# A change to a kernel

A Trainium2 kernel in raw Bass. Each change is traced through the code before it is run; then its result is given, and at the end why.

## The inputs

From the reference program:

~~~python
D_MODEL = 1024
BATCH = 1
SEQ = 128
DEPTH = 2
DEC_BATCH = 1
DEC_SEQ = 256
PAST_LEN = 128
GRID_W = 64
N_EVEN = (DEPTH + 1) // 2
N_ODD = DEPTH // 2
RMS_EPS = 1e-6
NEG_INF = -1e30
SSD_INNER = D_MODEL
SSD_HEADDIM = 64
SSD_HEADS = SSD_INNER // SSD_HEADDIM
SSD_GROUPS = 2
SSD_STATE = 128
SSD_CONV = 5
SSD_CHUNK = 128
SSD_XBC = SSD_INNER + 2 * SSD_GROUPS * SSD_STATE
HY_CH = D_MODEL
HY_ORDER = 2
HY_SHORT = 3
HY_BANDS = 16
HY_FEAT = 1 + 2 * HY_BANDS
HY_HID = 64
HY_MIN_DECAY = abs(math.log(1e-2) / 1.5)
HY_MAX_DECAY = abs(math.log(1e-2) / 0.3)
EVEN_IN = SSD_INNER + SSD_XBC + SSD_HEADS + 3 * HY_CH
EVEN_OUT = SSD_INNER + HY_CH
HEAD_DIM = 64
NA_HEADS = D_MODEL // 128
NA_WIDTH = NA_HEADS * HEAD_DIM
NA_WIN_R = 8
NA_WIN_C = 16
NA_QCB = 16
NA_KCB = NA_QCB + NA_WIN_C
MLA_HEADS = D_MODEL // 128
MLA_Q_RANK = D_MODEL // 4
MLA_KV_RANK = D_MODEL // 8
MLA_NOPE = 64
MLA_ROPE = 32
MLA_V = 64
MLA_QK = MLA_NOPE + MLA_ROPE
ROPE_FREQS = MLA_ROPE // 4
MOE_GROUPS = 4
~~~

The reference program's inputs, by name, type and shape:

~~~text
x_prompt: float32 [1, 128, 1024]
x_sample: float32 [1, 256, 1024]
state_ssd: float32 [1, 1, 2, 16, 64, 128]
cache_na_k: float32 [1, 1, 8, 128, 64]
cache_na_v: float32 [1, 1, 8, 128, 64]
cache_mla_ckv: float32 [1, 1, 128, 128]
cache_mla_krope: float32 [1, 1, 128, 32]
c: float32 [1, 1024]
c_ctx: float32 [1024]
w_ada: float32 [2, 1024, 6144]
b_ada: float32 [2, 6144]
norm_mix: float32 [2, 1024]
norm_ffn: float32 [2, 1024]
norm_final: float32 [1024]
ev_w_in: float32 [1, 1024, 5648]
ev_conv_w: float32 [1, 5, 1536]
ev_conv_b: float32 [1, 1536]
ssd_A_log: float32 [1, 2, 16]
ssd_dt_bias: float32 [1, 2, 16]
ssd_d: float32 [1, 16]
ssd_norm: float32 [1, 1024]
hy_conv_w: float32 [1, 3, 3072]
hy_conv_b: float32 [1, 3072]
hy_w1: float32 [1, 33, 64]
hy_b1: float32 [1, 64]
hy_w2: float32 [1, 64, 64]
hy_b2: float32 [1, 64]
hy_w3: float32 [1, 64, 4096]
hy_freq: float32 [1, 2, 64]
hy_bias: float32 [1, 2, 1024]
ev_w_out: float32 [1, 2048, 1024]
od_w_in: float32 [1, 1024, 1952]
mla_q_norm: float32 [1, 256]
mla_w_uq: float32 [1, 256, 768]
mla_kv_norm: float32 [1, 128]
mla_w_ukv: float32 [1, 128, 1024]
na_rel_bias: float32 [1, 8, 15, 31]
od_w_out: float32 [1, 1024, 1024]
moe_w_gr: float32 [2, 1024, 4]
moe_b_gr: float32 [2, 4]
moe_w_er: float32 [2, 1024, 32]
moe_b_er: float32 [2, 32]
moe_w_gate: float32 [2, 32, 1024, 256]
moe_w_up: float32 [2, 32, 1024, 256]
moe_w_down: float32 [2, 32, 256, 1024]
~~~

## The kernel

This version passes the check below. Parts that the changes do not touch are left out, as marked.

~~~python
from contextlib import ExitStack
import math
import numpy as np
import concourse.bass as bass
from concourse import mybir
F32 = mybir.dt.float32
I32 = mybir.dt.int32
BF16 = mybir.dt.bfloat16
ALU = mybir.AluOpType
ACT = mybir.ActivationFunctionType
AX_X = mybir.AxisListType.X
P = 128
D = 1024
KD = D // P
LP, LS = 128, 256
T = LP + LS
NT = T // P
SEGS = ((0, LP), (LP, T))
EPS = 1e-6
HEADS, HDIM, STATE, GROUPS = 16, 64, 128, 2
# ... lines 21 to 24 left out
HY_TAPS, HY_HID, HY_FEAT, HY_BANDS = 3, 64, 33, 16
COL_XBC, COL_DT, COL_HY = D, D + XBC, D + XBC + HEADS
AH, AD = 8, 64
GRID_W, WIN_R, WIN_C = 64, 8, 16
ROPE = 32
QK = AD + ROPE
# ... lines 31 to 47 left out
ADA_AFTER = {("xbc", 3): (0, 4), ("xbc", 7): (0, 6), ("xbc", 11): (0, 8), ("z", 3): (0, 10),
             ("hy", 0, 3): (1, 0), ("hy", 0, 7): (1, 2), ("hy", 1, 3): (1, 4), ("hy", 1, 7): (1, 6, 8), ("hy", 2, 3): (1, 10)}
def stream_plan():
    first = [("ada", 0, 0), ("ada", 0, 2)]
    for kind in [("xbc",)] * 3 + [("z",)] * 2 + [("hy", q) for q in range(3) for _ in range(2)]:
        block = kind + (sum(x[:-1] == kind for x in first),)
        first.append(block)
        if block == ("xbc", 0):
            first += [("ada", 0, 1), ("ada", 0, 3)]
        l, *bs = ADA_AFTER.get(kind + (4 * block[-1] + 3,), (0,))
        for b in bs:
            first += [("ada", l, b), ("ada", l, b + 1)]
    first += [("wout", b) for b in range(4)]
    second = [("od", b) for b in (3, 0, 1, 2)] + [("odout", b) for b in range(2)]
    return first, second
FIRST, SECOND = stream_plan()
LOADS = FIRST + SECOND
LOAD_AT = {n: k for k, n in enumerate(LOADS)}
SSD_NEXT = LOAD_AT[("hy", 0, 0)] + NSLOT - 1
# ... lines 67 to 69 left out
HY_LENT = (len(FIRST) - 5) % NSLOT
OUT_BANK = (6, 0, 1, 4, 5, 2, 3, 7)
FILTERS_AFTER = ("hy", 2, 5)
LAST_UTK, LAST_SPEC_S, LAST_INV = ("utk", *HYO[-1], 1), ("inv", *HYO[-1], 0, 0), ("inv", *HYO[-1], 1, 1)
assert len(FIRST) % NSLOT == 3 and len(SECOND) % NSLOT == 0 and 3 * PAIRS % NSLOT == 0
TURNS = [(kind, i, g) for kind in ("na", "ml") for g in range(AH // 2) for i in ("p", 0, 1)]
QUADS = [(t, q) for t in range(NT) for q in range(4)]
ADA_BANK = 7
STATE_AFTER = {-1: 0, 0: 1, 1: 2, 2: 3}
FILL_BANK = (ADA_BANK, ADA_BANK - 1)
# ... lines 80 to 86 stand in the diff
    def job(name, by, block=None, bank=None):
        j.append((name, by, block, bank))
    def ada(l, b):
        for i in range(2):
            job(("adaw", l, b + i), "act" if (l, b + i) in ADA_ENDS else "none", ("ada", l, b + i), ADA_BANK)
        if (l, b + 1) in ADA_ENDS:
            job(("ada", l, b + 1), "dve")
    def ada_after(name):
        l, *bs = ADA_AFTER.get(name, (0,))
        for b in bs:
            ada(l, b)
# ... lines 98 to 112 stand in the diff
    job(("dt",), "dve")
    for c in range(KD):
        job(("z", c), "act", ("z", c // 4) if c % 4 == 3 else None)
        ada_after(("z", c))
        if c >= Z_SCAN:
            t = c - Z_SCAN
            if t < NT:
                for half in range(2):
                    job(("xtk", t, half), "act")
                job(("btk", t), "act")
            elif t == NT:
# ... lines 124 to 161 left out
        for t, bank in ((0, 6), (2, 7), (1, 6)):
# ... lines 163 to 260 left out
PLAN = bank_plan()
JOB = {n: i for i, (n, _, _, _) in enumerate(PLAN)}
assert len(JOB) == len(PLAN)
TAKER = [by for _, by, _, _ in PLAN]
# ... lines 265 to 268 left out
def bank_order():
    at, held, banks, prior = 7, {}, [], []
    for i, (_, _, _, bank) in enumerate(PLAN):
# ... lines 272 to 281 left out
ROWS = [[("c_ctx", 8), ("c", 8), ("norm_mix", 16), ("norm_ffn", 16), ("norm_final", 8), ("ssd_norm", 8),
         ("mla_q_norm", 2), ("mla_kv_norm", 1), ("ev_conv_b", 12), ("hy_conv_b", 24)],
        [("b_ada", 96)], [("hy_conv_w", 72)], [("ev_conv_w", 60)]]
PAR = {}
for i, tile in enumerate(ROWS):
    at = 0
# ... lines 288 to 290 left out
NROWS = [sum(n for _, n in tile) for tile in ROWS]
# ... lines 292 to 294 left out
NCST = 6 * P
def host_constants():
    i = np.arange(P)
    row, col = i[:, None], i[None, :]
    cst = np.concatenate([row == col, row > col, row <= col, row < col, row >= col,
# ... lines 300 to 314 left out
        both = [(np.cos(x) + np.sin(x), np.cos(x) - np.sin(x))
                for x in ((a + 0.5) * (f0 + 0.5) * math.pi / n for f0 in (even, odd))]
# ... lines 317 to 347 left out
    pick = (i[:, None] % 32 == np.arange(24)[None]).astype(np.float32)
# ... lines 349 to 351 left out
def build_kernel(nc, A, K, outs):
    with ExitStack() as ctx:
        sems = {}
        def S(name):
            if name not in sems:
                sems[name] = ctx.enter_context(nc.semaphore(name))
            return sems[name]
# ... lines 359 to 362 left out
        hT = sb("hT", [P, KD, T])
        cst = sb("cst", [P, NCST])
        par = sb("par", [P, 4 * P + KD])
        mod = sb("mod", [P, 2, 48, 2])
        gmod = sb("gmod", [P, 4, KD, 2])
# ... lines 368 to 371 left out
        sgn, eps = small[:, -5:-4], small[:, -4:-3]
        counti = sb("counti", [P, 1], I32)
        ar = sb("arena", [P, 19744])
        psum = ctx.enter_context(nc.psum_tensor("bank", [P, 8, 512], F32))
# ... lines 376 to 378 left out
        outs_d = [nc.dram_tensor("expert_rows%d" % l, (2 * T, D), F32).ap() for l in range(2)]
        ident = cst[:, C_ID:C_ID + P]
        after, upto = cst[:, C_GT:C_GT + P], cst[:, C_LE:C_LE + P]
        before, since = cst[:, C_LT:C_LT + P], cst[:, C_GE:C_GE + P]
# ... lines 383 to 392 left out
        prow = area(16000, 4, P)
        d2 = area(16512, 2)
        d8 = area(16514, P)
        conds = (area(18944, KD, 54), area(13848, KD, 54))
        pick = scr[:, 512:536]
        ada_rows = rstdw[:, :]
        lgT = (rstdw[:, 0:P], rstdw[:, P:2 * P])
        xn = {w: area(8192 if w == "mix0" else 14336, NT, D) for w in ("mix0", "ffn0", "mix1", "ffn1")}
# ... lines 401 to 403 left out
        spare = scr[:, 511:512]
# ... lines 405 to 496 left out
        oT = hT
# ... lines 498 to 502 left out
        onehots = [area(at, NT, T // 2).bitcast(BF16) for at in (3072, 3968)]
# ... lines 504 to 517 left out
        scati = area(18432, 96).bitcast(I32)
        late = area(2048, SLOT)
        idxc = scr[:, 608:612].bitcast(I32)
        ysw = scr[:, 612:618]
        SQ_N = [("ssd", KD), ("q", 2), ("kv", 1)]
        def sq_base(which):
            return sum(n for i, (w, n) in enumerate(SQ_N) if i < [x for x, _ in SQ_N].index(which))
        NORMS = ["mix0", "ffn0", "mix1", "ffn1", "final"]
        MOD_AT = {"mix0": (0, 0), "ffn0": (0, 24), "mix1": (1, 0), "ffn1": (1, 24)}
        def cols(t):
            return slice(t * P, (t + 1) * P)
# ... lines 529 to 543 stand in the diff
            def __init__(self, eng, name):
                self.eng, self.sem, self.n = eng, S(name), 0
            def __call__(self, ins):
                self.n += 1
                ins.then_inc(self.sem, 1)
                self.eng.wait_ge(self.sem, self.n)
        def slot(k):
            return ring[:, (k % NSLOT) * SLOT:(k % NSLOT + 1) * SLOT]
        def block_source(b):
            if b[0] == "ada":
                return A["w_ada"][b[1], :, b[2] * 512:(b[2] + 1) * 512].rearrange("(k p) n -> p k n", p=P)
            if b[0] == "z":
                return A["ev_w_in"][0, :, b[1] * 512:(b[1] + 1) * 512].rearrange("(k p) n -> p k n", p=P)
            if b[0] == "xbc":
                return A["ev_w_in"][0, :, COL_XBC + b[1] * 512:COL_XBC + (b[1] + 1) * 512].rearrange("(k p) n -> p k n", p=P)
            if b[0] == "hy":
                c0 = COL_HY + b[1] * D + b[2] * 512
                return A["ev_w_in"][0, :, c0:c0 + 512].rearrange("(k p) n -> p k n", p=P)
            if b[0] == "wout":
                return A["ev_w_out"][0, b[1] * 512:(b[1] + 1) * 512, :].rearrange("(k p) n -> p k n", p=P)
            if b[0] == "od":
                w = 512 if b[1] < 3 else 416
                return A["od_w_in"][0, :, b[1] * 512:b[1] * 512 + w].rearrange("(k p) n -> p k n", p=P)
            return A["od_w_out"][0, :, b[1] * 512:(b[1] + 1) * 512].rearrange("(k p) n -> p k n", p=P)
        def block_view(b):
            s = slot(LOAD_AT[b])
            if b == ("od", 3):
                return s[:, 0:8 * 416].rearrange("p (k n) -> p k n", k=8)
            return s.rearrange("p (k n) -> p k n", k=4 if b[0] == "wout" else 8)
# ... lines 573 to 576 left out
        def expert_full(eng, l, n, b, part):
            sem, k = expert_sem(l, place_of(n, part, b), part), len(PLACES[part])
            if isinstance(n, int):
                eng.wait_ge(sem, 16 * sum(place_of(m, part, m % 2) == place_of(n, part, b) for m in range(n + 1)))
            else:
                eng.wait_ge(sem, 8 * n + 16 * (PLACES[part].count(b) + 1) - 8 * (k + b))
        def trips(eng, l):
            eng.wait_ge(S("trips%d" % l), 1)
# ... lines 585 to 587 left out
        def _(sp):
            for t in range(NT):
                src = A["x_prompt"][0] if t == 0 else A["x_sample"][0, (t - 1) * P:t * P, :]
                sp.dma_start(xR[:, t, :], src).then_inc(S("x_in"), 16)
            def static_load(k, first_after_experts):
                s = k % NSLOT
                if k == len(FIRST) - 1:
                    sp.wait_ge(done, JOB[LAST_SPEC_S] + 1)
                elif k == SSD_NEXT:
                    sp.wait_ge(done, JOB[("y", NT - 1, 3)] + 1)
                elif k >= NSLOT and not first_after_experts:
                    sp.wait_ge(done, LAST_USE[LOADS[k - NSLOT]] + 1)
                sp.dma_start(block_view(LOADS[k]), block_source(LOADS[k])).then_inc(S("full%d" % s), 16)
            def expert_source(l, pair, part):
                name = ("moe_w_gate", "moe_w_up", "moe_w_down")[part]
                src = A[name][l].rearrange("(q e) (p k) n -> q p e (k n)", e=2, p=P)
# ... lines 604 to 606 left out
            def ahead_load(l, part):
                if part == 2:
                    sp.wait_ge(done, JOB[("xn", "ffn%d" % l, NT - 1, 1)] + 1)
                elif l == 0:
                    sp.wait_ge(done, JOB[LAST_UTK if part == 0 else LAST_INV] + 1)
                else:
                    sp.wait_ge(done, JOB[LAST_MIXED] + 1)
                    sp.wait_ge(S("cache_out"), 64)
                sp.dma_start(halves(ahead[part]), expert_source(l, AHEAD, part)).then_inc(expert_sem(l, 2, part), 16)
            def first_load(l, m, part):
                s = 3 * m + part
                last = max(k for k in range(len(FIRST) if l == 0 else len(LOADS)) if k % NSLOT == s)
                if l == 0 and s == HY_SLOTS[0]:
                    sp.wait_ge(done, JOB[LAST_SPEC_S] + 1)
                elif l == 0 and s == HY_LENT:
                    sp.wait_ge(done, JOB[LAST_INV] + 1)
                elif l == 1 and s >= 3:
                    sp.wait_ge(done, JOB[(("vm", 3), LAST_SCORES_NA, LAST_MIXED)[s - 3]] + 1)
                elif LAST_USE[LOADS[last]] is None:
                    sp.wait_ge(S("wout_used"), LOADS[last][1] + 1)
                else:
                    sp.wait_ge(done, LAST_USE[LOADS[last]] + 1)
                sp.dma_start(halves(expert_place(m, part)), expert_source(l, m, part)).then_inc(expert_sem(l, m, part), 16)
            def late_load(l):
                sp.wait_ge(S("rows_out"), 16 * NT * (l + 1))
                sp.wait_ge(S("stores"), l + 1)
                sp.wait_ge(S("gather%d_0" % l), 16)
                sp.wait_ge(S("gather%d_1" % l), 16)
                sp.dma_start(halves(late), expert_source(l, 3, 0)).then_inc(expert_sem(l, 3, 0), 16)
            def next_load(l, used, n, b, pair, part):
                place = place_of(n, part, b)
                sp.wait_ge(S(("g_done%d", "gu_done%d", "down_done%d")[part] % l), used + 1)
                sp.dma_start(halves(expert_place(place, part)), expert_source(l, pair, part)).then_inc(expert_sem(l, place, part), 16)
            def expert_loads(l):
                if l == 0:
                    ahead_load(l, 0)
                    first_load(l, 1, 0)
                    static_load(n1 - 1, False)
# ... lines 645 to 665 left out
                r = trips(sp, l)
                with sp.Fori(4, r - 1) as i:
# ... lines 668 to 670 left out
                            next_load(l, m, m + 2, b, (m + 2) % PAIRS, part)
                        next_load(l, m - 1, m + 1, 1 - b, (m + 1) % PAIRS, 2)
                next_load(l, 2 * r - 3, 2 * r - 1, 1, PAIRS - 1, 2)
                return r
            def row_loads(l, r):
                for b in range(2):
                    sp.wait_ge(S("stored%d_%d" % (l, b)), 16 * r)
                src = outs_d[l].rearrange("(c t p) n -> t p c n", c=2, p=P)
                for h in range(2):
                    sp.dma_start(yg[0][:, :, wide(h)], src[0][:, :, wide(h)]).then_inc(S("yg0%d" % h), 16)
# ... lines 681 to 691 stand in the diff
                s = k % NSLOT
                gone = 2 * r - (1 if s < 3 else 0)
                sp.wait_ge(S("down_done0") if s % 3 == 2 else S("gu_done0"), gone)
                sp.wait_ge(S("yg%d" % (NT - 1)), 16)
                static_load(k, True)
            r = expert_loads(1)
            row_loads(1, r)
        @block.tensor
        def _(pe):
            state = {"i": 0}
            def open_bank(*name):
                i = state["i"]
                assert PLAN[i][0] == name, (PLAN[i][0], name)
                state["i"] += 1
                if PRIOR[i] is not None:
                    took(pe, *PLAN[PRIOR[i]][0])
                return banks[BANK[i]]
            def mm(out, lhsT, rhs, start, stop_):
                return nc.tensor.matmul(out, lhsT, rhs, start=start, stop=stop_, skip_group_check=True)
            def tr(out, in_):
                n = in_.shape[0]
                return nc.tensor.transpose(out, in_, ident[0:n, 0:n])
            def arrived(b):
                k = LOAD_AT[b]
                pe.wait_ge(S("full%d" % (k % NSLOT)), 16 * (k // NSLOT + 1))
# ... lines 717 to 721 left out
            def ada(l, b0):
                for b in (b0, b0 + 1):
                    ps = open_bank("adaw", l, b)
                    first = ADA_ENDS[min(e for e in ADA_ENDS if e >= (l, b))]
                    at = 22 - 2 * (b - first)
                    arrived(("ada", l, b))
                    if (l, b) == (1, 0):
                        pe.wait_ge(S("silc"), 2)
                    w = block_view(("ada", l, b))
                    for k in range(KD):
                        g = k % 4
                        last = nc.tensor.matmul(ps[32 * g:32 * g + 32, :], conds[l][:, k, at:at + 32],
                                                w[:, k, :], start=b == first and k < 4, stop=(l, b) in ADA_ENDS and k >= 4,
                                                tile_position=(0, 32 * g), skip_group_check=True)
                    last.then_inc(done, 1)
                if (l, b0 + 1) in ADA_ENDS:
                    n = 2 * (b0 + 2 - ADA_ENDS[(l, b0 + 1)])
                    ps = open_bank("ada", l, b0 + 1)
                    took(pe, "adaw", l, b0 + 1)
                    for m in range(4):
                        last = mm(ps[:, n * m:n * m + n], ada_rows[:, m * P:(m + 1) * P], pick[:, 0:n], True, True)
                    last.then_inc(done, 1)
            def ada_after(*name):
                l, *bs = ADA_AFTER.get(name, (0,))
                for b in bs:
                    ada(l, b)
            def sum_squares(which, src, n):
                ps = open_bank("ss", which)
                for k in range(n):
                    pe.wait_ge(S("sq"), sq_base(which) + k + 1)
                    last = mm(ps[:, 0:T], ones, src[:, k, :], k == 0, k == n - 1)
                last.then_inc(done, 1)
            def scaled(which, t):
                for h in range(2):
                    ps = open_bank("xn", which, t, h)
                    pe.wait_ge(S("xn%d" % h), NT * NORMS.index(which) + t + 1)
                    for c in range(4):
                        last = tr(ps[:, cols(c)], xn[which][:, t, cols(4 * h + c)])
                    last.then_inc(done, 1)
# ... lines 761 to 817 stand in the diff
                ada_after("xbc", c)
            for c in range(4, KX):
                if c % 4 == 0:
                    arrived(("xbc", c // 4))
                project(("xbc", c), block_view(("xbc", c // 4)), c % 4 * P, hT)
                ada_after("xbc", c)
            ps = open_bank("dt")
            pe.wait_ge(S("dtin"), 16 * 3)
            for t in range(NT):
                for k in range(KD):
                    last = mm(ps[:, t * HEADS:(t + 1) * HEADS], hT[:, k, t * P:(t + 1) * P], wdtt[:, k, :], k == 0, k == KD - 1)
            last.then_inc(done, 1)
            def token_tiles(t):
                for half in range(2):
                    ps = open_bank("xtk", t, half)
                    for c in range(4):
                        last = tr(ps[:, c * P:(c + 1) * P], xbcT[:, half * 4 + c, t * P:(t + 1) * P])
                    last.then_inc(done, 1)
                ps = open_bank("btk", t)
                for g in range(2):
                    last = tr(ps[:, g * P:(g + 1) * P], xbcT[:, KD + g, t * P:(t + 1) * P])
                last.then_inc(done, 1)
            for c in range(KD):
                if c % 4 == 0:
                    arrived(("z", c // 4))
                project(("z", c), block_view(("z", c // 4)), c % 4 * P, hT)
                ada_after("z", c)
                if c == Z_SCAN:
                    pe.wait_ge(S("xbc"), KX)
                if Z_SCAN <= c < Z_SCAN + NT:
                    token_tiles(c - Z_SCAN)
                elif c == Z_SCAN + NT:
# ... lines 850 to 947 left out
            def tokens(b, o):
                src = u0T if o == 0 else p1T
# ... lines 950 to 960 left out
            def filters(turn, b, o):
                for i, (s, x, t) in enumerate(HY_FILTERS):
                    ps = open_bank("PQ", b, o, s, x, t)
                    mm(ps[:, :], (hsP, hsQ)[x][:, cols(s + t)], w3s[:, b, o, :], True, True).then_inc(done, 1)
# ... lines 965 to 1102 left out
            def logits(l, t):
                ps = open_bank("lg", l, t)
                took(pe, "rt", l, t)
                tr(ps[:, 0:NG + E], lgT[t % 2][0:NG + E, :]).then_inc(done, 1)
# ... lines 1107 to 1258 left out
            tr(ps[0:QK, P:2 * P], kr96).then_inc(done, 1)
# ... lines 1260 to 1262 left out
            tr(ps[:, P:P + QK], latT[0:QK, 3, 0:P]).then_inc(done, 1)
# ... lines 1264 to 1320 left out
            def turned(n):
                nk = 1 if TURNS[n][1] == "p" else 3
                pe.wait_ge(S("prob"), n + 1)
                for a in range(2):
                    ps = open_bank("turned", n, a)
                    for j in range(nk):
                        last = tr(ps[:, j * P:(j + 1) * P], prob[n % 3][:, a, j * P:(j + 1) * P])
# ... lines 1328 to 1344 left out
                if n + 2 < len(TURNS):
                    scores(n + 2)
                if 0 <= n < len(TURNS):
                    turned(n)
                if n >= 1:
                    mixed(n - 1)
            took(pe, *LAST_MIXED)
            second_outward()
            last_norm(1)
            moe(1)
# ... lines 1355 to 1361 stand in the diff
                    src = A[name]
                    if len(src.shape) == 1:
                        src = src.rearrange("(r p) -> r p", p=P)
                    elif len(src.shape) == 2:
# ... lines 1366 to 1373 stand in the diff
            squared = [0]
            def squares(t, h):
                A_(unread, xR[:, t, wide(h)], ACT.Square, scale=D ** -0.5, accum_out=nsum[:, t, h:h + 1]).then_inc(S("xsq"), 1)
                squared[0] += 1
                act.wait_ge(S("xsq"), squared[0])
                if h == 0:
                    A_(nsum[:, t, 0:1], nsum[:, t, 0:1], ACT.Identity, bias=eps[:, 0:1]).then_inc(S("xsq"), 1)
                    squared[0] += 1
                else:
                    act.wait_ge(S("xsq"), squared[0])
                    A_(nrs[:, t:t + 1], nsum[:, t, 0:1], ACT.Sqrt, bias=nsum[:, t, 1:2]).then_inc(S("xrt"), 1)
            def scale(which, t):
                act.wait_ge(S("xrs"), NT * NORMS.index(which) + t + 1)
                A_(xn[which][:, t, 0:512], xR[:, t, 0:512], ACT.Copy, scale=nrs[:, t:t + 1]).then_inc(S("xn0"), 1)
            def take_logits(l, t):
                full(act, "rt", l, t)
                A_(lgT[t % 2][0:NG + E, :], bank("rt", l, t)[0:NG + E, 0:P], ACT.Copy).then_inc(taken["act"], 1)
            def take_scaled(which, t):
# ... lines 1392 to 1394 left out
                full(act, "xn", which, t, 0)
                for c in range(4):
                    last = A_(hT[:, c, cols(t)], bank("xn", which, t, 0)[:, cols(c)], ACT.Identity, scale=gmod[:, i, c, v:v + 1],
                              bias=mod[:, l, chunk0 + c, v:v + 1])
                last.then_inc(taken["act"], 1)
            def ada(l, b0):
                if (l, b0 + 1) in ADA_ENDS:
                    full(act, "adaw", l, b0 + 1)
                    if l == 1:
                        act.wait_ge(S("yn"), KD)
                    A_(ada_rows, bank("adaw", l, b0 + 1)[:, :], ACT.Copy).then_inc(taken["act"], 1)
            def ada_after(*name):
                l, *bs = ADA_AFTER.get(name, (0,))
                for b in bs:
                    ada(l, b)
            def conditions(l):
# ... lines 1411 to 1418 stand in the diff
                if t:
                    scale("mix0", t - 1)
# ... lines 1421 to 1444 stand in the diff
                        act.wait_ge(S("conv"), c - 1)
                    full(act, "xbc", c)
                    ps = bank("xbc", c)
                    A_(cpad[:, c % 2, PAD:PAD + LP], ps[:, 0:LP], ACT.Copy)
                    A_(cpad[:, c % 2, 2 * PAD + LP:2 * PAD + T], ps[:, LP:T], ACT.Copy).then_inc(taken["act"], 1)
                    ada_after("xbc", c)
                if c:
                    act.wait_ge(S("conv"), c)
                    A_(xbcT[:, c - 1, 0:LP], cacc[:, (c - 1) % 2, 0:LP], ACT.Silu)
                    A_(xbcT[:, c - 1, LP:T], cacc[:, (c - 1) % 2, LP + PAD:T + PAD], ACT.Silu).then_inc(S("xbc"), 1)
# ... lines 1455 to 1460 left out
            def ramps(n):
                t, q = QUADS[n]
                for d, (dst, m) in enumerate(((rfs[n % 2], upto), (rbs[n % 2], since))):
                    for j in range(4):
                        last = A_(dst[:, j, :], m, ACT.Copy, scale=dta[:, t, d, 4 * q + j:4 * q + j + 1])
                    last.then_inc(S("rfb"), 1)
            act.wait_ge(S("dta"), 1)
            act.wait_ge(S("xbc"), KX)
            for c in range(KD):
# ... lines 1470 to 1472 left out
                if Z_SCAN <= c < Z_SCAN + NT:
                    t = c - Z_SCAN
                    for half in range(2):
                        full(act, "xtk", t, half)
                        A_(xtok[:, t, half * 512:(half + 1) * 512], bank("xtk", t, half)[:, :], ACT.Copy).then_inc(taken["act"], 1)
                    full(act, "btk", t)
                    A_(btok[:, t, :], bank("btk", t)[:, 0:2 * STATE], ACT.Copy).then_inc(taken["act"], 1)
                    if t == 0:
                        ramps(0)
                elif c == Z_SCAN + NT:
# ... lines 1483 to 1488 left out
            def take_state(d):
                for g in range(2):
                    full(act, "st0", d, g)
                    stout = stouts[2 * d + g]
                    A_(stout, bank("st0", d, g)[:, :].rearrange("p (c n) -> p c n", c=4), ACT.Copy).then_inc(taken["act"], 1)
# ... lines 1494 to 1496 left out
                if d == 0:
                    for i in range(2):
                        for g in range(2):
                            full(act, "sinit", i, g)
                            A_(sent[:, 3 * i, g * 512:(g + 1) * 512], bank("sinit", i, g)[:, :], ACT.Copy).then_inc(taken["act"], 1)
# ... lines 1502 to 1513 left out
            def pad_chunk(c):
# ... lines 1515 to 1517 left out
                A_(hpad[:, c % 2, 2 + LP:2 + T], ps[:, LP:T], ACT.Copy).then_inc(taken["act"], 1)
# ... lines 1519 to 1522 left out
            def take_filters(turn, b, o):
                for s, x, t in HY_FILTERS:
                    full(act, "PQ", b, o, s, x, t)
                    A_(filt(turn, s, x, t), bank("PQ", b, o, s, x, t)[:, :], ACT.Copy).then_inc(taken["act"], 1)
            act.wait_ge(S("const"), 2)
            conditions(1)
            for c in range(3 * KD):
# ... lines 1530 to 1532 left out
                if ("hy", c // KD, c % KD) in F_AFTER:
# ... lines 1534 to 1536 left out
                    src = farg[0:HY_HID, :] if i == 0 else farg
                    A_(dst, src, ACT.Sin).then_inc(S("fsin"), 1)
# ... lines 1539 to 1542 left out
                if (c // KD, c % KD) == GATES_AFTER:
                    for l in range(2):
                        full(act, "gr", l)
                        A_(gstage[0:KD, l, :], bank("gr", l)[0:KD, :], ACT.Copy).then_inc(taken["act"], 1)
# ... lines 1547 to 1551 left out
            for turn, (b, o) in enumerate(HYO):
                for t in (0, 2, 1):
                    full(act, "utk", b, o, t)
                    A_(ut[:, t, :], bank("utk", b, o, t)[:, :], ACT.Copy).then_inc(taken["act"], 1)
# ... lines 1556 to 1560 left out
                A_(him[0], bank("H", b, o, 1)[:, :], ACT.Copy).then_inc(taken["act"], 1)
# ... lines 1562 to 1564 left out
                A_(gsin, bank("G", b, o, 2)[:, :], ACT.Copy).then_inc(taken["act"], 1)
            def moe(l):
# ... lines 1567 to 1581 left out
                for t in range(NT):
                    if t == 1:
                        take_logits(l, 2)
                    for h in range(2):
                        full(act, "htk", l, t, h)
                        A_(htok[:, t, wide(h)], bank("htk", l, t, h)[:, :], ACT.Copy).then_inc(taken["act"], 1)
                    took(act, "htk", l, t, 1)
                    act.dma_start(rows_d[l][cols(t), :], htok[:, t, :]).then_inc(S("rows_out"), 16)
# ... lines 1590 to 1597 left out
                def take_rows(n, b):
                    act.wait_ge(s["x_ps"], n + 1)
                    A_(xsT[:, 0:512], banks[0][:, :], ACT.Copy).then_inc(s["x_act"], 1)
# ... lines 1601 to 1605 left out
                def take_hidden(n, b):
# ... lines 1607 to 1609 left out
                    A_(hidT, banks[4][:, 0:HID], ACT.Copy).then_inc(s["ht_act"], 1)
                def take_down(n, b, stored):
                    act.wait_ge(s["down_done"], n + 1)
                    act.wait_ge(S("stored%d_%d" % (l, 1 - b)), stored)
                    A_(ob[:, 0:512], banks[5][:, :], ACT.Copy).then_inc(s["d_act"], 1)
# ... lines 1615 to 1631 left out
                def weigh(t):
                    for h in range(2):
                        act.wait_ge(S("yg0%d" % h if t == 0 else "yg%d" % t), 16 * (l + 1))
                        A_(yg[t][:, 0, wide(h)], yg[t][:, 0, wide(h)], ACT.Copy, scale=ysw[:, t:t + 1]).then_inc(S("y0"), 1)
# ... lines 1636 to 1654 left out
            for c in range(4):
                m = QK if c == 3 else P
                full(act, "lat", c)
                A_(latT[0:m, c, :], bank("lat", c)[0:m, 0:T], ACT.Copy).then_inc(taken["act"], 1)
# ... lines 1659 to 1662 left out
            for c in range(8):
                full(act, "qk", c)
                dst = qT[:, c, :] if c < 4 else kT[:, c - 4, 0:T]
                A_(dst, bank("qk", c)[:, 0:T], ACT.Copy).then_inc(taken["act"], 1)
                if c == 2:
                    root("q", QR)
                    full(act, "ss", "kv")
                    A_(rkv, bank("ss", "kv")[:, 0:T], ACT.Sqrt, bias=eps[:, 0:1], scale=1.0 / P).then_inc(taken["act"], 1)
# ... lines 1671 to 1677 left out
            A_(krto, bank("ckvtok")[:, P:P + QK], ACT.Copy).then_inc(taken["act"], 1)
# ... lines 1679 to 1681 left out
            for h in range(AH):
                full(act, "qm", h)
                A_(qmT[0:QK, h, :], bank("qm", h)[0:QK, 0:T], ACT.Copy).then_inc(taken["act"], 1)
                full(act, "km", h)
                A_(kmT[0:AD, h, :], bank("km", h)[0:AD, :], ACT.Copy).then_inc(taken["act"], 1)
            for t in range(4):
                full(act, "vm", t)
                A_(vm[:, t, :], bank("vm", t)[:, :], ACT.Copy).then_inc(taken["act"], 1)
            for t in range(NT):
                full(act, "v", t)
                A_(vtok[:, t, :], bank("v", t)[:, :], ACT.Copy).then_inc(taken["act"], 1)
            full(act, "ktok")
            A_(ktok, bank("ktok")[:, :], ACT.Copy).then_inc(taken["act"], 1)
            full(act, "kctx")
            A_(kT[:, :, T:T + P], bank("kctx")[:, :].rearrange("p (c n) -> p c n", c=4), ACT.Copy).then_inc(taken["act"], 1)
# ... lines 1697 to 1699 left out
            def exps(n):
                kind, i, g = TURNS[n]
                b, w = n % 3, (1 if i == "p" else 3) * P
                scale = (AD if kind == "na" else QK) ** -0.5
# ... lines 1704 to 1709 left out
            def take_turned(n):
# ... lines 1711 to 1714 left out
                A_(probT[n % 2][:, 0, 0:w], bank("turned", n, 0)[:, 0:w], ACT.Copy).then_inc(taken["act"], 1)
            def take_mixed(n):
# ... lines 1717 to 1719 left out
                A_(oT[:, (0 if kind == "na" else 4) + g, q0:q0 + P], bank("mixed", n)[:, 0:P], ACT.Copy).then_inc(taken["act"], 1)
# ... lines 1721 to 1736 left out
        def _(dve):
            TT, TS, STT = nc.vector.tensor_tensor, nc.vector.tensor_scalar, nc.vector.scalar_tensor_tensor
# ... lines 1739 to 1749 left out
            def ada(l, b0):
                if (l, b0 + 1) in ADA_ENDS:
                    first = ADA_ENDS[(l, b0 + 1)]
                    n = b0 + 2 - first
                    full(dve, "ada", l, b0 + 1)
                    bias = par[:, PAR["b_ada"] + l * 48 + 4 * first:PAR["b_ada"] + l * 48 + 4 * (first + n)]
# ... lines 1756 to 1768 left out
            def root(which, t):
# ... lines 1770 to 1773 left out
                if which != "final":
                    TS(xn[which][:, t, 512:D], xR[:, t, 512:D], nrs[:, t:t + 1], None, mult).then_inc(S("xn1"), 1)
            def take_scaled(which, t):
                l, chunk0 = MOD_AT[which]
                i, v = NORMS.index(which), min(t, 1)
                full(dve, "xn", which, t, 1)
                for c in range(4):
                    last = TS(hT[:, 4 + c, cols(t)], bank("xn", which, t, 1)[:, cols(c)], gmod[:, i, 4 + c, v:v + 1],
                              mod[:, l, chunk0 + 4 + c, v:v + 1], mult, add)
# ... lines 1783 to 1790 left out
            nc.vector.memset(eps[:, :], EPS)
            nc.vector.memset(conds[0], 0.0)
# ... lines 1793 to 1795 left out
            dve.wait_ge(S("cst_in"), 16)
            for t in range(NT):
                root("mix0", t)
            took(dve, "par", 3)
            def first_mod(g):
                full(dve, "ada", 0, g + 2)
                at = PAR["b_ada"]
                bias = par[:, at:at + 16].rearrange("p (j g m) -> p g j m", j=2, g=2)[:, g]
                sums = bank("ada", 0, g + 2)[:, 0:16].rearrange("p (m b v) -> p b m v", m=4, b=2)
                take(TT(mod[:, 0, 0:16, :].rearrange("p (j g m) v -> p g j m v", j=2, g=2)[:, g], sums, over(bias, 2), add))
                took(dve, "ada", 0, g + 2)
                ks = slice(4 * g, 4 * g + 4)
                gains = STT(out=gmod[:, 0, ks, :], in0=mod[:, 0, 8 + 4 * g:12 + 4 * g, :], scalar=1.0,
                            in1=over(par[:, PAR["norm_mix"] + 4 * g:PAR["norm_mix"] + 4 * g + 4], 2), op0=add, op1=mult)
                gains.then_inc(S("first_gain"), 1)
# ... lines 1811 to 1825 stand in the diff
                if c >= 2:
                    dve.wait_ge(S("xbc"), c - 1)
                src, acc = cpad[:, c % 2, :], cacc[:, c % 2, 0:n]
                link(TS(acc, src[:, 0:n], col("ev_conv_w", c), col("ev_conv_b", c), mult, add))
                for k in range(1, TAPS):
                    last = STT(out=acc, in0=src[:, k:k + n], scalar=col("ev_conv_w", k * KX + c), in1=acc, op0=mult, op1=add)
                    if k < TAPS - 1:
                        link(last)
                last.then_inc(S("conv"), 1)
                ada_after("xbc", c)
# ... lines 1836 to 1844 left out
            TS(dtw[:, 2, :], dtw[:, 1, :], 1.0, None, add).then_inc(S("dt_one"), 1)
            dve.wait_ge(S("dt_one"), 1)
            link(TS(dtw[:, 4, :], dtw[:, 2, :], -1.0, None, add))
# ... lines 1848 to 1867 left out
            def enter_state(d):
                src, dst, t = ((0, 1, 1), (3, 2, 2))[d]
# ... lines 1870 to 1890 left out
            def state_terms(t, d):
# ... lines 1892 to 1895 left out
                for g in range(2):
                    full(dve, "off", t, d, g)
                    ps = bank("off", t, d, g)[:, :]
                    at = d * HEADS + 8 * g
# ... lines 1900 to 1940 left out
            def filter_args(i):
# ... lines 1942 to 1953 left out
                TS(a, a, 3.1415925, -3.1415925, ALU.min, ALU.max).then_inc(S("farg"), 1)
            n = T + 1
            for c in range(3 * KD):
                q, k = divmod(c, KD)
                took(dve, "hy", q, k)
                src, acc = hpad[:, c % 2, :], hacc[:, c % 2, 0:n]
# ... lines 1960 to 1971 left out
                if (q, k) == (2, 3):
# ... lines 1973 to 1978 left out
                    TS(hsQ, hsP, sgn[:, 0:1], None, mult).then_inc(S("hs"), 1)
# ... lines 1980 to 2185 left out
            def top_scores(n):
                kind, i, g = TURNS[n]
                b, w = n % 3, (1 if i == "p" else 3) * P
                scale = (AD if kind == "na" else QK) ** -0.5
# ... lines 2190 to 2195 left out
                TS(nrows[:, b, 1, :], nrows[:, b, 0, :], -scale, None, mult).then_inc(S("negm"), 1)
# ... lines 2197 to 2259 left out
        def _(pool):
            dma = pool.dma_start
            dma(small[:, 0:-4], K["k_small"]).then_inc(S("small_in"), 16)
            dma(pick, K["k_pick"]).then_inc(S("small_in"), 16)
# ... lines 2264 to 2273 left out
            pool.wait_ge(S("xbc"), KX)
# ... lines 2275 to 2284 left out
            nc.gpsimd.memset(conds[1], 0.0).then_inc(S("const"), 1)
            with nc.allow_non_contiguous_dma(reason="a few small parameters"):
                dma(dft, K["k_dft"]).then_inc(S("hyc_in"), 16)
                dma(w1t[0:HY_FEAT, :], A["hy_w1"][0]).then_inc(S("hyc_in"), 16)
                dma(featt[0:HY_FEAT, :], K["k_feat"]).then_inc(S("hyc_in"), 16)
                for j in range(2):
                    dma(w2t[0:HY_HID, j * HY_HID:(j + 1) * HY_HID], A["hy_w2"][0]).then_inc(S("hyc_in"), 16)
                for src, c, n in ((A["hy_b1"][0], 0, 1), (A["hy_freq"][0, 0], 1, 1), (A["hy_b2"][0], 2, 2), (A["hy_freq"][0, 1], 3, 2)):
                    for j in range(n):
                        dma(fpar[j * HY_HID:(j + 1) * HY_HID, c:c + 1], src.rearrange("(p o) -> p o", o=1)).then_inc(S("hyc_in"), 16)
            w3 = A["hy_w3"][0].rearrange("a (o d n) -> a d o n", o=2, d=2)
            for which, (block, b) in enumerate(((LOADS[HY_PARAMS[0]], 0), (LOADS[HY_PARAMS[1]], 1))):
                pool.wait_ge(done, LAST_USE[block] + 1)
                if which == 0:
                    dma(flip, K["k_flip"]).then_inc(S("hypar0_in"), 16)
# ... lines 2300 to 2307 left out
                dma(decay[b], K["k_decay"][:, :, b * 512:(b + 1) * 512].rearrange("t p n -> p t n")).then_inc(S("hypar%d_in" % which), 16)
            pool.wait_ge(S("hypar0_in"), 16 * 6)
            for turn, (b, o) in enumerate(HYO):
                if turn == 1:
                    pool.wait_ge(S("hypar1_in"), 16 * 3)
                for s, x, t in HY_FILTERS:
                    took(pool, "PQ", b, o, s, x, t)
                    at = filt(turn, s, x, t)
                    nc.gpsimd.tensor_tensor(at, at, decay[b][:, s + t, :], ALU.mult).then_inc(S("pq"), 1)
            def moe(l):
# ... lines 2318 to 2329 left out
                dma(slotrow, K["k_slots"]).then_inc(sem, 16)
# ... lines 2331 to 2335 left out
                def gather(n, b):
# ... lines 2337 to 2339 left out
                    if isinstance(n, int):
                        at = tbli[:, n:n + 1]
                        pool.wait_ge(S("rows_out"), 16 * NT * (l + 1))
                    else:
                        at = idxc[:, b:b + 1]
                        need = pool.to_reg(n - 3)
                        nc.gpsimd.tensor_copy(at, tbli[:, bass.ds(n, 1)]).then_inc(S("idx%d" % l), 1)
# ... lines 2347 to 2392 left out
            dma(nmask, K["k_mask"].rearrange("i p n -> p i n")).then_inc(S("nactx_in"), 16)
            dma(rope[AD:QK, :, :], K["k_rope"]).then_inc(S("nactx_in"), 16)
            dma(rev, K["k_rev"]).then_inc(S("nactx_in"), 16)
# ... lines 2396 to 2401 left out
            def bias_load(i, h):
                tab = A["na_rel_bias"]
                for pr_ in range(2):
                    base = h * 465 + (6 - 2 * i + pr_) * 31 - (GRID_W - WIN_C)
                    src = bass.AP(tab.tensor, base, [[1, GRID_W], [31, LS // GRID_W], [1, GRID_W]])
                    dst = nbias[pr_ * GRID_W:(pr_ + 1) * GRID_W, i, h, :].rearrange("p (a c) -> p a c", a=LS // GRID_W)
                    dma(dst, src).then_inc(S("nbias"), 16)
# ... lines 2409 to 2445 left out
~~~

## The check

Each version is built for the chip and then run in the instruction-level simulator with its race detector on. The run must end, and the outputs must be finite and agree with the reference within bounds. A version can fail by a data race, a semaphore race, a deadlock, NaN or inf, wrong values, a read of memory that it has not written, or a refusal by the build. The simulator fills memory that was never written with NaN and refuses most reads of bytes that still belong to an earlier tile.

## Change 1, to the kernel above

~~~diff
--- before.py
+++ after.py
@@ -80,7 +80,8 @@
 OFF_AFTER = {1: (1, 0), 3: (1, 1), 5: (2, 0), 6: (2, 1)}
 HY_FILTERS = [(s, x, t) for s in range(2) for x in range(2) for t in range(s + 1)]
 Z_SCAN = 3
-FIRST_TAKER = ("act", "dve")
+FIRST_MOD = {"act": [(0, 0), (0, 2), (1, 0), (2, 0), (2, 2), (3, 0)],
+             "dve": [(0, 1), (1, 1), (1, 2), (2, 1), (3, 1), (3, 2)]}
 ADA_ENDS = {(0, 3): 0, (0, 11): 4, (1, 11): 0}
 def bank_plan():
     j = []
@@ -98,15 +99,19 @@
     def scaled(which, t, early="", own=(None, None)):
         job(("xn", which, t, 0), "act" + early, None, own[0])
         job(("xn", which, t, 1), "dve" + early, None, own[1])
-    for i in range(5):
-        job(("par", i), "act")
-    for h in range(2):
-        for t in range(NT):
-            job(("xn", "mix0", t, h), FIRST_TAKER[(t + h) % 2] + "_first")
+    job(("cond",), "act")
     for g in range(2):
         job(("adaw", 0, g), "none", ("ada", 0, g), ADA_BANK)
+        if g == 0:
+            for i in range(5):
+                job(("par", i), "act")
+            for t in range(NT):
+                job(("xn", "mix0", t, 0), "first")
         job(("adaw", 0, g + 2), "act", ("ada", 0, g + 2), ADA_BANK)
         job(("ada", 0, g + 2), "dve", None, ADA_BANK)
+        if g == 0:
+            for t in range(NT):
+                job(("xn", "mix0", t, 1), "first")
     for c in range(KX):
         job(("xbc", c), "act", ("xbc", c // 4) if c % 4 == 3 else None)
         ada_after(("xbc", c))
@@ -529,15 +534,20 @@
         def wide(h):
             return slice(h * 512, (h + 1) * 512)
         done = S("pe_done")
-        taken = {x: S(x + "_took") for x in ("act", "dve", "act_first", "dve_first")}
+        taken = {x: S(x + "_took") for x in ("act", "dve")}
         def full(eng, *name):
             eng.wait_ge(done, JOB[name] + 1)
         def took(eng, *name):
             i = JOB[name]
             if TAKER[i] == "none" and name[0] == "U":
                 i += 1
-            if TAKER[i] != "none":
+            if TAKER[i] == "first":
+                first_taken(eng, name[3], 3)
+            elif TAKER[i] != "none":
                 eng.wait_ge(taken[TAKER[i]], RANK[i])
+        def first_taken(eng, h, c):
+            for x, order in FIRST_MOD.items():
+                eng.wait_ge(S(x + "_first"), len(order) * h + sum(k <= c for k, _ in order))
         def bank(*name):
             return banks[BANK[JOB[name]]]
         class Chain:
@@ -681,11 +691,15 @@
                 for t in range(1, NT):
                     sp.dma_start(yg[t], src[t]).then_inc(S("yg%d" % t), 16)
             n1 = len(FIRST)
+            first_k = LOAD_AT[("xbc", 0)]
             for k in range(n1 - 1):
-                if k == 1:
-                    sp.wait_ge(S("rows_in"), 16 * sum(len(t) for t in ROWS))
-                    sp.wait_ge(S("small_in"), 16 * 2)
-                static_load(k, False)
+                if k == first_k:
+                    sp.dma_start(block_view(LOADS[k])[:, 0:4, :], block_source(LOADS[k])[:, 0:4, :]).then_inc(S("first_x_in"), 16)
+                else:
+                    static_load(k, False)
+                if k == LOAD_AT[("ada", 0, 3)]:
+                    sp.dma_start(block_view(("xbc", 0))[:, 4:8, :], block_source(("xbc", 0))[:, 4:8, :])\
+                        .then_inc(S("full%d" % first_k), 16)
             r = expert_loads(0)
             row_loads(0, r)
             for k in range(n1, len(LOADS)):
@@ -761,57 +775,64 @@
             def mixer_input(which, t=NT - 1):
                 took(pe, "xn", which, t, 0)
                 took(pe, "xn", which, t, 1)
+            def first_ada_block(b, j):
+                ps = open_bank("adaw", 0, b)
+                arrived(("ada", 0, b))
+                w = block_view(("ada", 0, b))
+                for k in range(KD):
+                    q = k % 4
+                    last = nc.tensor.matmul(ps[32 * q:32 * q + 32, :], conds[0][:, k, 22 - 2 * j:54 - 2 * j], w[:, k, :],
+                                            start=j == 0 and k < 4, stop=j == 1 and k >= 4, tile_position=(0, 32 * q),
+                                            skip_group_check=True)
+                last.then_inc(done, 1)
+            def first_ada_sums(g):
+                ps = open_bank("ada", 0, g + 2)
+                took(pe, "adaw", 0, g + 2)
+                for m in range(4):
+                    last = mm(ps[:, 4 * m:4 * m + 4], ada_rows[:, m * P:(m + 1) * P], pick[:, 0:4], True, True)
+                last.then_inc(done, 1)
+            def first_scaled(t, h):
+                ps = open_bank("xn", "mix0", t, h)
+                pe.wait_ge(S("xn%d" % h), t + 1)
+                for c in range(4):
+                    last = tr(ps[:, cols(c)], xn["mix0"][:, t, cols(4 * h + c)])
+                last.then_inc(done, 1)
+            def first_x(c, h):
+                w = block_view(("xbc", 0))
+                for k in range(4 * h, 4 * h + 4):
+                    if c == 0:
+                        first_taken(pe, h, k % 4)
+                    last = mm(bank("xbc", c)[:, 0:T], w[:, k, c * P:(c + 1) * P], hT[:, k, :], k == 0, k == KD - 1)
+                return last
             pe.wait_ge(S("cst_in"), 16)
-            pe.wait_ge(S("rows_in"), 16 * sum(len(t) for t in ROWS))
+            pe.wait_ge(S("cond_in"), 16 * 2)
+            ps = open_bank("cond")
+            tr(ps[:, 0:2 * KD], prow[0:2 * KD, 0, :]).then_inc(done, 1)
+            pe.wait_ge(S("silc"), 1)
+            first_ada_block(0, 0)
+            pe.wait_ge(S("rows_in"), 16 * (sum(len(t) for t in ROWS) - 2))
             for i in range(4):
                 ps = open_bank("par", i)
                 tr(ps[:, 0:NROWS[i]], prow[0:NROWS[i], i, :]).then_inc(done, 1)
             ps = open_bank("par", 4)
             pe.wait_ge(S("d8"), 1)
             tr(ps[:, 0:KD], d8[0:KD, :]).then_inc(done, 1)
-            for h in range(2):
-                for t in range(NT):
-                    ps = open_bank("xn", "mix0", t, h)
-                    pe.wait_ge(S("xn%d" % h), t + 1)
-                    for c in range(4):
-                        last = tr(ps[:, cols(c)], xn["mix0"][:, t, cols(4 * h + c)])
-                    last.then_inc(done, 1)
-            pe.wait_ge(S("silc"), 1)
+            for t in range(NT):
+                first_scaled(t, 0)
+            first_ada_block(2, 1)
             pe.wait_ge(S("small_in"), 16 * 2)
-            def first_ada(g):
-                for j in range(2):
-                    b = g + 2 * j
-                    ps = open_bank("adaw", 0, b)
-                    arrived(("ada", 0, b))
-                    w = block_view(("ada", 0, b))
-                    for k in range(KD):
-                        q = k % 4
-                        last = nc.tensor.matmul(ps[32 * q:32 * q + 32, :], conds[0][:, k, 22 - 2 * j:54 - 2 * j], w[:, k, :],
-                                                start=j == 0 and k < 4, stop=j == 1 and k >= 4, tile_position=(0, 32 * q),
-                                                skip_group_check=True)
-                    last.then_inc(done, 1)
-                ps = open_bank("ada", 0, g + 2)
-                took(pe, "adaw", 0, g + 2)
-                for m in range(4):
-                    last = mm(ps[:, 4 * m:4 * m + 4], ada_rows[:, m * P:(m + 1) * P], pick[:, 0:4], True, True)
-                last.then_inc(done, 1)
-            def first_x(c, h):
-                w = block_view(("xbc", 0))
-                for k in range(4 * h, 4 * h + 4):
-                    last = mm(bank("xbc", c)[:, 0:T], w[:, k, c * P:(c + 1) * P], hT[:, k, :], k == 0, k == KD - 1)
-                return last
-            def first_half_ready(h):
-                for t in range(NT):
-                    took(pe, "xn", "mix0", t, h)
-            first_ada(0)
-            first_half_ready(0)
-            arrived(("xbc", 0))
+            first_ada_sums(0)
+            for t in range(NT):
+                first_scaled(t, 1)
+            pe.wait_ge(S("first_x_in"), 16)
             for c in range(4):
                 if c == 3:
-                    first_ada(1)
+                    first_ada_block(1, 0)
+                    first_ada_block(3, 1)
                 took(pe, *PLAN[PRIOR[JOB[("xbc", c)]]][0])
                 first_x(c, 0)
-            first_half_ready(1)
+            first_ada_sums(1)
+            arrived(("xbc", 0))
             for c in range(4):
                 open_bank("xbc", c)
                 first_x(c, 1).then_inc(done, 1)
@@ -1355,7 +1376,8 @@
         @block.scalar
         def _(act):
             A_ = nc.scalar.activation
-            act.dma_start(cst[:, :], K["k_cst"]).then_inc(S("cst_in"), 16)
+            def take_cst():
+                act.dma_start(cst[:, :], K["k_cst"]).then_inc(S("cst_in"), 16)
             for i, tile in enumerate(ROWS):
                 at = 0
                 for name, n in tile:
@@ -1366,8 +1388,10 @@
                         src = src.rearrange("a (r p) -> (a r) p", p=P)
                     else:
                         src = src.rearrange("a b (r p) -> (a b r) p", p=P)
-                    act.dma_start(prow[at:at + n, i, :], src).then_inc(S("rows_in"), 16)
+                    act.dma_start(prow[at:at + n, i, :], src).then_inc(S("cond_in" if at + n <= 2 * KD and i == 0 else "rows_in"), 16)
                     at += n
+                    if i == 0 and at == 2 * KD:
+                        take_cst()
             def root(which, width):
                 full(act, "ss", which)
                 A_(rstd, bank("ss", which)[:, 0:T], ACT.Sqrt, bias=eps[:, 0:1], scale=1.0 / width).then_inc(taken["act"], 1)
@@ -1411,8 +1435,12 @@
                 A_(conds[l][:, :, 22:24].rearrange("p k v -> p v k"), par[:, 0:2 * KD].rearrange("p (v k) -> p v k", v=2),
                    ACT.Silu).then_inc(S("silc"), 1)
             act.wait_ge(S("const"), 1)
+            full(act, "cond")
+            A_(par[:, 0:2 * KD], bank("cond")[:, 0:2 * KD], ACT.Copy).then_inc(taken["act"], 1)
+            took(act, "cond")
+            conditions(0)
+            A_(spare, eps[:, 0:1], ACT.Sqrt)
             act.wait_ge(S("x_in"), 16 * NT)
-            A_(spare, eps[:, 0:1], ACT.Sqrt)
             for t in range(NT):
                 for h in range(2):
                     squares(t, h)
@@ -1421,24 +1449,19 @@
             scale("mix0", NT - 1)
             for i in range(4):
                 full(act, "par", i)
-                A_(par[:, i * P:i * P + NROWS[i]], bank("par", i)[:, 0:NROWS[i]], ACT.Copy).then_inc(taken["act"], 1)
+                at = 0 if i else 2 * KD
+                A_(par[:, i * P + at:i * P + NROWS[i]], bank("par", i)[:, at:NROWS[i]], ACT.Copy).then_inc(taken["act"], 1)
             full(act, "par", 4)
             A_(par[:, PAR["ssd_d"]:PAR["ssd_d"] + KD], bank("par", 4)[:, 0:KD], ACT.Copy).then_inc(taken["act"], 1)
-            took(act, "par", 4)
-            conditions(0)
             for g in range(2):
                 full(act, "adaw", 0, g + 2)
                 A_(ada_rows, bank("adaw", 0, g + 2)[:, :], ACT.Copy).then_inc(taken["act"], 1)
                 act.wait_ge(S("first_gain"), g + 1)
-                for t in range(NT):
-                    if (t + g) % 2 == 0:
-                        v = min(t, 1)
-                        full(act, "xn", "mix0", t, g)
-                        for c in range(4):
-                            k = 4 * g + c
-                            last = A_(hT[:, k, cols(t)], bank("xn", "mix0", t, g)[:, cols(c)], ACT.Identity, scale=gmod[:, 0, k, v:v + 1],
-                                      bias=mod[:, 0, k, v:v + 1])
-                        last.then_inc(taken["act_first"], 1)
+                full(act, "xn", "mix0", NT - 1, g)
+                for c, t in FIRST_MOD["act"]:
+                    k, v = 4 * g + c, min(t, 1)
+                    A_(hT[:, k, cols(t)], bank("xn", "mix0", t, g)[:, cols(c)], ACT.Identity, scale=gmod[:, 0, k, v:v + 1],
+                       bias=mod[:, 0, k, v:v + 1]).then_inc(S("act_first"), 1)
             for c in range(KX + 1):
                 if c < KX:
                     if c >= 2:
@@ -1811,15 +1834,11 @@
                 dve.wait_ge(S("first_gain"), g + 1)
             for g in range(2):
                 first_mod(g)
-                for t in range(NT):
-                    if (t + g) % 2 == 1:
-                        v = min(t, 1)
-                        full(dve, "xn", "mix0", t, g)
-                        for c in range(4):
-                            k = 4 * g + c
-                            last = TS(hT[:, k, cols(t)], bank("xn", "mix0", t, g)[:, cols(c)], gmod[:, 0, k, v:v + 1],
-                                      mod[:, 0, k, v:v + 1], mult, add)
-                        last.then_inc(taken["dve_first"], 1)
+                full(dve, "xn", "mix0", NT - 1, g)
+                for c, t in FIRST_MOD["dve"]:
+                    k, v = 4 * g + c, min(t, 1)
+                    TS(hT[:, k, cols(t)], bank("xn", "mix0", t, g)[:, cols(c)], gmod[:, 0, k, v:v + 1],
+                       mod[:, 0, k, v:v + 1], mult, add).then_inc(S("dve_first"), 1)
             n = T + PAD
             for c in range(KX):
                 took(dve, "xbc", c)
~~~

### Trace

1. The hunks, in order.
- `FIRST_TAKER` becomes `FIRST_MOD`, which holds lists of (chunk c, tile t) pairs per engine.
- `bank_plan` gains the job `("cond",)`. The `par` jobs and, with taker "first", the `("xn","mix0",t,h)` jobs move between the `adaw` jobs.
- `taken` loses two semaphores. `took` gains a "first" branch, and `first_taken` is new.
- Sync queue: the waits on `rows_in` and `small_in` go. Block `("xbc",0)` loads in two halves, on `first_x_in` and `full%d`.
- PE: a new `cond` transpose, `first_ada` split into blocks and sums, `first_scaled`, and per-chunk waits in `first_x`.
- ACT DMAs: `c_ctx` and `c` increment `cond_in`, and the `cst` load follows them.
- ACT: copies `cond` into `par[:, 0:16]` and runs `conditions(0)` early.
- ACT: the `par` 0 copy starts at column 16, `took(act, "par", 4)` goes, and modulation follows `FIRST_MOD["act"]`.
- DVE: modulation follows `FIRST_MOD["dve"]`.

2. DMA counts. ROWS holds 10+1+1+1 = 13 entries. `c_ctx` gives at+n = 8 and `c` gives 16, so both go to `cond_in`, total 32, matching `16 * 2`. The other 11 give 176 = 16·(13−2) on `rows_in`. `take_cst()` fires once, at i = 0 and at = 16. Both waits ask for the full total.

3. Split load. `LOADS` begins ada00, ada02, xbc0, ada01, ada03, so first_k = 2. `first_x_in` reaches 16 before `first_x(c, 0)` reads `w[:, 0:4]`. The second half increments `full2`. `arrived(("xbc",0))` waits on `full(2 % NSLOT)` ≥ 16 before `first_x(c, 1)`. NSLOT is not printed; the two names agree if NSLOT > 2. The assertion `len(FIRST) % NSLOT == 3` forces NSLOT ≥ 4, so they agree. The static loads behind the dropped sync waits write `ring`, which neither `prow` nor `small` shares by name.

4. Plan order against PE order. The plan is cond, adaw00, par0..4, xn(0..2, 0), adaw02, ada02, xn(0..2, 1), adaw01, adaw03, ada03, xbc. PE opens banks in this order. `first_x(c, 0)` opens none and increments nothing. `done` therefore still counts jobs in index order.

5. Order of `taken["act"]`. In the plan the ACT-taken jobs are cond, par0..4, adaw02, adaw03, xbc0. ACT increments in that order. Does an early byte go unwritten? `par[:, 0:16]` is written by the `cond` copy, and `took(act, "cond")` precedes the Silu that reads it. The `par` 0 copy writes columns 16 onward, which do not overlap. `pick` is first read after `pe.wait_ge(S("small_in"), 16 * 2)`. `conds[0]` is read by PE after `silc` ≥ 1, which follows `const` ≥ 1; the increment of `const` after the memset is left out.

6. Coverage by `FIRST_MOD`.
- t=0: ACT takes c = 0, 1, 2, 3.
- t=1: DVE takes c = 0, 1, 2, 3.
- t=2: ACT takes c = 0 and 2, DVE takes c = 1 and 3.

All twelve pairs appear once. `first_taken(pe, 0, c)` waits for ACT at 2, 3, 5, 6 and DVE at 1, 3, 4, 6. These are the prefix lengths of lists sorted by c. For h = 1 each value is raised by 6, ending at 12. `took` passes `name[3]`, which is h, with c = 3, so a bank is reused only at 6 or 12 on both semaphores. The counts hold.

7. Do two engines touch one bank together? Before the change each `("xn","mix0",t,h)` bank had one reader, chosen by `(t + g) % 2`. Now `bank("xn","mix0",2,g)` has two.
- ACT reads columns 0:128 at its 2nd instruction and 256:384 at its 5th.
- DVE reads columns 128:256 at its 3rd instruction and 384:512 at its 6th.
- Each job owns one bank of 512 columns, and both engines read all 128 partitions, so they share every quadrant.

8. What orders those reads? ACT waits on `S("first_gain")` ≥ g+1 and on `full(act, "xn", "mix0", NT - 1, g)`. DVE waits on `S("first_gain")` ≥ g+1 and on `full(dve, "xn", "mix0", NT - 1, g)`. Both loops start from the same two events. Inside the loops there is no wait: ACT never waits on `dve_first`, and DVE never waits on `act_first`. Only PE consumes those semaphores. The Trainium skill, page "PSUM — Partial Sum Buffer", states that two engines on one bank × quadrant collide, a ScalarE read against a VectorE read included, even at disjoint columns. The four reads of the t = 2 bank are unordered between the engines, first at g = 0 and again at g = 1. The interleaving of the lists spaces them in time only, and no semaphore enforces it. This is a PSUM bank conflict.

9. `ada_rows` at g = 1. ACT overwrites it after `full(act, "adaw", 0, 3)`. That count of `done` lies beyond job ada02, whose matmuls read it, so the overwrite is ordered.

10. ADA_BANK reuse. `first_ada_block(1, 0)` opens adaw01, whose prior is ada02, taken by DVE in `first_mod(0)`. The accumulation group adaw00/adaw02 now stays open across the `cond`-later jobs par0..4 and xn(t, 0). A transpose into bank 7 would break it. `bank_order` is left out, so whether it holds bank 7 aside cannot be read.

11. Can the waits form a cycle? At c = 0..2, `took(pe, *PLAN[PRIOR[JOB[("xbc", c)]]][0])` runs before adaw01. If such a prior were an xn(t, 1) bank, PE would wait for 12 on `act_first`, which needs ada03, issued later by PE. The live banks are 7, three xn(t, 1) banks and four xbc banks, eight in all, so a fit exists. The assignment is left out. On the printed lines there is no cycle:
- PE `first_scaled(t, 0)` needs `xn0` from `scale`, which ACT issues before its `par` waits.
- `xn1` comes from DVE `root`, ahead of `took(dve, "par", 3)`.
- `first_x(3, 0)` follows the adaw03 block, and `first_ada_sums(1)` waits for ACT's copy, which comes after ACT's g = 0 loop.

12. Removed waits. `took(act, "par", 4)` guarded `conditions(0)`, now guarded by `took(act, "cond")`. `first_half_ready` is replaced by `first_taken` at c = 0 for every k, and later c follow on PE after those waits. `A_(spare, eps[:, 0:1], ACT.Sqrt)` still follows `const` ≥ 1. The operands are unchanged in kind: fp32 PSUM reads on ACT and DVE, with `ident[0:16, 0:16]` for the new transpose.

13. Weighing. Counts, job order and coverage are consistent. The questions in steps 10 and 11 rest on unprinted lines and decide nothing. The one fault in the printed code is in steps 7 and 8: ACT and DVE read `bank("xn","mix0",2,0)` with no semaphore between them, and the missing order holds on every schedule. The forecast is a failure by a PSUM bank conflict at the first modulation, g = 0.

Verdict before the run: it fails with a data race (chance of passing: 36 in 100).

### Result

The version failed with a data race.

~~~text
PsumBankConflict: PSUM bank conflict (core 0): DVE READ(bank) and the earlier Activation READ(bank) both use PSUM bank 2, partitions 0-31, and nothing orders them: the earlier instruction is Activation instruction #40 and engine DVE is only synchronized with Activation instructions through #38.
Prior Instruction I-4953 : ACT Activation out=[dt.float32@hT_set+256:[[3072, 128], [1, 128]]] in=[dt.float32@bank_set+1024:[[4096, 128], [1, 128]], dt.float32@mod_set+1:[[192, 128], [1, 1]], dt.float32@gmod_set+1:[[64, 128], [1, 1]], 0] func=ActivationFunctionType.Identity  update:S[act_first]++1
Current Instruction I-6279 : DVE TensorScalarPtr out=[dt.float32@hT_set+640:[[3072, 128], [1, 128]]] in=[dt.float32@bank_set+1152:[[4096, 128], [1, 128]], dt.float32@gmod_set+3:[[64, 128], [1, 1]], dt.float32@mod_set+3:[[192, 128], [1, 1]]] op0=AluOpType.mult reverse0=False op1=AluOpType.add reverse1=False apply_transpose=False is_tensor_scalar_addr=False is_scalar_tensor_tensor=False is_tensor_tensor_scan=False negate_second_output=False  update:S[dve_first]++1
~~~

## Trying a fix

Steps 7 and 8 found it: Activation #40 writes `hT_set+256` (c=0, t=2), DVE writes `hT_set+640` (c=1, t=2), both reading bank 2. DVE is synchronized only through #38. A repair must order each handover; waits keep the six-six split, whereas moving pairs would undo it.

~~~diff
--- before.py
+++ after.py
@@ -546,4 +546,8 @@
             elif TAKER[i] != "none":
                 eng.wait_ge(taken[TAKER[i]], RANK[i])
+        def first_turn(eng, x, h, c, t):
+            order = FIRST_MOD[x]
+            if (c - 1, t) in order:
+                eng.wait_ge(S(x + "_first"), len(order) * h + order.index((c - 1, t)) + 1)
         def first_taken(eng, h, c):
             for x, order in FIRST_MOD.items():
@@ -1460,4 +1464,5 @@
                 full(act, "xn", "mix0", NT - 1, g)
                 for c, t in FIRST_MOD["act"]:
+                    first_turn(act, "dve", g, c, t)
                     k, v = 4 * g + c, min(t, 1)
                     A_(hT[:, k, cols(t)], bank("xn", "mix0", t, g)[:, cols(c)], ACT.Identity, scale=gmod[:, 0, k, v:v + 1],
@@ -1837,4 +1842,5 @@
                 full(dve, "xn", "mix0", NT - 1, g)
                 for c, t in FIRST_MOD["dve"]:
+                    first_turn(dve, "act", g, c, t)
                     k, v = 4 * g + c, min(t, 1)
                     TS(hT[:, k, cols(t)], bank("xn", "mix0", t, g)[:, cols(c)], gmod[:, 0, k, v:v + 1],
~~~

For t = 2, DVE waits for `act_first` at 6g+2 before c = 1, ACT for `dve_first` at 6g+3 before c = 2, and DVE for `act_first` at 6g+5 before c = 3. The chain orders all four reads and has no cycle; later increments follow the counted ones. Tiles 0 and 1 keep one reader. Left-out bank assignment could still hide a second fault, but bank 2 fits a rotation that spares bank 7. Chance of passing: 86 in 100.

The patched version passed the check.

The run confirms that the three waits per half order the t = 2 reads, and that their chain ends; the patched version was not run on a chip. It cures the fault and keeps the split of six instructions per engine and half. Given up is the free running of the two loops: a wait also holds back later entries for tiles 0 and 1. The forecast's rotation that spares bank 7 is a guess at left-out lines.

## Why change 1 failed

The Trainium skill, page "PSUM — Partial Sum Buffer", gives the rule: two engines on one bank × quadrant at once collide, read against read and at disjoint columns included. Before the change `FIRST_TAKER[(t + h) % 2]` gave each bank a single reader, so the reads of these banks needed no order between ACT and DVE. On a chip, reads that overlap in time raise `PSUM_COLLISION` (status 1004) and mostly return wrong data (not run).

The trace in hindsight. Steps 7 and 8 decided it: step 7 listed ACT's 2nd instruction (columns 0:128) and DVE's 3rd (128:256), the pair reported.

Steps 3 (`ring`), 5 (`const`), 10 and 11 (`bank_order`) rested on left-out lines. The patched version changes none of those lines and passes, so in the simulator the open adaw group keeps its sums and no wait cycle forms; this settles nothing about the chip. The other unordered t = 2 reads, at g = 0 and g = 1, were not reported because the first conflict ended the run; the patched version orders them by the same waits. The trace named no second fault, and the passing run showed none.

To carry over. When PSUM evacuation is redistributed between ScalarE and VectorE, list the readers of each bank × quadrant. Two engines whose accesses share a bank × quadrant, even at disjoint columns, need an order between them, such as a semaphore wait; without one, the split must go by bank or by quadrant.
